# A change to a kernel

A Trainium2 kernel in Tile. Each change is traced through the code before it is run; then its result is given, and at the end why.

## The inputs

From the reference program:

~~~python
D_MODEL = 1024
BATCH = 1
SEQ = 512
DEPTH = 2
GRID_W = 64
CTX_LEN = 256
ROPE_THETA = 10000.0
NORM_EPS = 1e-6
SUBLN_EPS = 1e-5
LN_EPS = 1e-5
Q_BLOCK = 128
A_GROUPS = 8
A_WIDTH = D_MODEL // 2
A_GROUP_DIM = A_WIDTH // A_GROUPS
A_CHUNK = 128
B_HEADS = 4
B_HEAD_DIM = 64
B_V_DIM = 2 * B_HEAD_DIM
B_WIDTH = B_HEADS * B_V_DIM
B_QK = B_HEADS * 2 * B_HEAD_DIM
EVEN_IN = 3 * A_WIDTH + 2 * B_QK + 2 * B_WIDTH
EVEN_MIX = A_WIDTH + B_WIDTH
EVEN_SPLITS = (A_WIDTH, 2 * A_WIDTH, 3 * A_WIDTH, 3 * A_WIDTH + B_QK,
               3 * A_WIDTH + 2 * B_QK, 3 * A_WIDTH + 2 * B_QK + B_WIDTH)
C_HEADS = 8
C_NOPE = 128
C_ROPE = 64
C_V = 128
C_Q_RANK = 256
C_KV_RANK = 128
C_WIDTH = C_HEADS * C_V
ODD_IN = C_Q_RANK + C_KV_RANK + C_ROPE + C_WIDTH
ODD_SPLITS = (C_Q_RANK, C_Q_RANK + C_KV_RANK, C_Q_RANK + C_KV_RANK + C_ROPE)
N_EVEN = (DEPTH + 1) // 2
N_ODD = DEPTH // 2
kernel_name = 'hybrid_gmlp_diffattn_mla_prefix_dit'
F32 = jnp.float32
~~~

The reference program's inputs, by name, type and shape:

~~~text
x: float32 [1, 512, 1024]
c: float32 [1, 1024]
ctx: float32 [1, 256, 1024]
c_ctx: float32 [1024]
norm_w: float32 [2, 1024]
ada_w: float32 [2, 1024, 3072]
ada_b: float32 [2, 3072]
even_w_in: float32 [1, 1024, 3584]
a_ws: float32 [1, 8, 128, 128]
a_bs: float32 [1, 8, 128]
a_ln_w: float32 [1, 512]
a_ln_b: float32 [1, 512]
b_lq1: float32 [1, 64]
b_lk1: float32 [1, 64]
b_lq2: float32 [1, 64]
b_lk2: float32 [1, 64]
b_subln_w: float32 [1, 128]
even_w_out: float32 [1, 1024, 1024]
odd_w_in: float32 [1, 1024, 1472]
c_q_norm_w: float32 [1, 256]
c_wq_b: float32 [1, 256, 1536]
c_kv_norm_w: float32 [1, 128]
c_wkv_b: float32 [1, 128, 2048]
odd_w_out: float32 [1, 1024, 1024]
final_w: float32 [1024]
~~~

## The kernel

This version passes the check below.

~~~python
import math
from contextlib import ExitStack
import numpy as np
import concourse.bass as bass
import concourse.tile as tile
from concourse import mybir
from concourse.masks import make_identity
from concourse._compat import with_exitstack
F32 = mybir.dt.float32
F32R = mybir.dt.float32r
AF = mybir.ActivationFunctionType
ALU = mybir.AluOpType
AX = mybir.AxisListType
PSUM = bass.MemoryType.PSUM
P = 128
D = 1024
NL = 512
NC_ = 256
NT = 768
LAM_INIT = 0.8 - 0.6 * math.exp(-0.3 * 0)
ROT = [i ^ 16 for i in range(32)]
KP0, KP1 = 3, 2
C_SCALE = 192.0 ** -0.5
@with_exitstack
def tile_backbone(ctx: ExitStack, tc: tile.TileContext, a: dict, out: bass.AP):
    nc = tc.nc
    PE, ACT, DVE, POOL, SP = nc.tensor, nc.scalar, nc.vector, nc.gpsimd, nc.sync
    cst = ctx.enter_context(tc.tile_pool(name="cst", bufs=1))
    wp = ctx.enter_context(tc.tile_pool(name="wp", bufs=4))
    sp = ctx.enter_context(tc.tile_pool(name="sp", bufs=2))
    ps_mm = ctx.enter_context(tc.tile_pool(name="ps_mm", bufs=2, space=PSUM))
    ps_s = ctx.enter_context(tc.tile_pool(name="ps_s", bufs=2, space=PSUM))
    ps_t = ctx.enter_context(tc.tile_pool(name="ps_t", bufs=2, space=PSUM))
    n_ = [0]
    def nm(s):
        n_[0] += 1
        return f"{s}_{n_[0]}"
    def pool(name, side):
        return tc.alloc_tile_pool(name=name, bufs=1, side=side, reuse_waits="tile")
    def til(pl, shape, dt, tag, bufs=1):
        return pl.tile(shape, dt, tag=tag, name=nm(tag), bufs=bufs)
    def mm_ps():
        return ps_mm.tile([P, 512], F32, tag="mm", name=nm("mm"))
    def tr_ps():
        return ps_t.tile([P, 512], F32, tag="tr", name=nm("tr"))
    def small(n=8):
        return sp.tile([P, n], F32, tag=f"s{n}", name=nm("s"), bufs=12 if n == 8 else 2)
    def split(src, h, l, scale=None, eng=None):
        if scale is None:
            ACT.activation(h, src, AF.Copy)
            (eng or DVE).tensor_tensor(l, src, h.bitcast(F32), op=ALU.subtract)
        else:
            ACT.activation(h, src, AF.Copy, scale=scale)
            DVE.scalar_tensor_tensor(l, src, scale, h.bitcast(F32), op0=ALU.mult, op1=ALU.subtract)
    def silu2(dst, src):
        ACT.activation(dst, src, AF.Tanh, scale=0.5)
        DVE.scalar_tensor_tensor(dst, dst, 1.0, src, op0=ALU.add, op1=ALU.mult)
    def mm3(ps, lhs, rhs, first, last):
        (lh, ll), (rh, rl) = lhs, rhs
        PE.matmul(ps, lh, rh, start=first, stop=False)
        PE.matmul(ps, lh, rl, start=False, stop=False)
        PE.matmul(ps, ll, rh, start=False, stop=last)
    def const(name, shape):
        t = cst.tile(shape, F32, name=name + "_sb")
        SP.dma_start(t, a[name])
        return t
    cvec = const("cvec", [P, 8, 2])
    p_xt = pool("xt", "left")
    p_mix = pool("mix", "left")
    p_in = pool("in", "right")
    def load_ada(pl, ch, q, bufs):
        w = til(pl, [P, 4, 512], F32, "ada", bufs)
        SP.dma_start(w, a["ada"][ch, q].rearrange("p (k n) -> p k n", k=4))
        return w
    adaw = [[load_ada(p_in, 0, q, 5) for q in range(2)]]
    xq = []
    for j in range(4):
        t = til(p_in, [P, 6, 256], F32, "x", 4)
        SP.dma_start(t, a["x"][j])
        xq.append(t)
    adab = const("adab", [P, 2, 6, 4])
    normw = const("normw", [P, 2, 8])
    ident = cst.tile([P, P], F32, name="ident")
    make_identity(nc, ident)
    ones = cst.tile([P, 1], F32, name="ones")
    DVE.memset(ones, 1.0)
    mhalf = cst.tile([P, 32], F32, name="mhalf")
    DVE.memset(mhalf, -0.5)
    def rsqrt(dst, src, n):
        POOL.tensor_tensor(dst, src, mhalf[:, :n], op=ALU.pow)
    csil = cst.tile([P, 8, 2], F32, name="csil")
    ACT.activation(csil, cvec, AF.Silu)
    AD = cst.tile([P, 2, 6, 4, 2], F32, name="AD")
    gT = cst.tile([P, 2, 8, 2], F32, name="gT")
    def shift_of(li, kt, v):
        return AD[:, li, kt // 2, kt % 2, v:v + 1]
    def ada_acc(acc, w, kts, nv, first):
        for i, kt in enumerate(kts):
            for v in range(nv):
                if first and i == 0:
                    DVE.tensor_scalar(acc[:, v, :], w[:, i, :], csil[:, kt, v:v + 1], None, op0=ALU.mult)
                else:
                    DVE.scalar_tensor_tensor(acc[:, v, :], w[:, i, :], csil[:, kt, v:v + 1], acc[:, v, :],
                                             op0=ALU.mult, op1=ALU.add)
    pick = cst.tile([P, 2, 2], F32, name="pick")
    DVE.memset(pick, 0.0)
    for v in range(2):
        DVE.memset(pick[:, v, v:v + 1], 1.0)
    def ada_finish(pl, li, j, acc, nv, w=None, kts=()):
        ps = tr_ps()
        for i, kt in enumerate(kts):
            PE.matmul(ps[:2, :], csil[:, kt, :], w[:, i, :], start=i == 0, stop=False)
        for v in range(nv):
            PE.matmul(ps[:2, :], pick[:, v, :], acc[:, v, :], start=v == 0 and not kts, stop=v == nv - 1)
        r = til(pl, [2, 512], F32, "adar", 2)
        ACT.activation(r, ps[:2, :], AF.Copy)
        ps = tr_ps()
        for b in range(4):
            PE.transpose(ps[:, 2 * b:2 * b + 2], r[:, b * P:(b + 1) * P], ident[:2, :2])
        DVE.tensor_tensor(AD[:, li, j, :, :nv], ps[:, :8].rearrange("p (b v) -> p b v", v=2)[:, :, :nv],
                          adab[:, li, j, :].unsqueeze(2).to_broadcast([P, 4, nv]), op=ALU.add)
        if j < 4:
            DVE.scalar_tensor_tensor(gT[:, li, 2 * j:2 * j + 2, :], AD[:, li, j, 2:4, :], 1.0,
                                     normw[:, li, 2 * j:2 * j + 2].unsqueeze(2).to_broadcast([P, 2, 2]),
                                     op0=ALU.add, op1=ALU.mult)
    def ada_start(j, ws):
        kp = KP0 if j == 0 else KP1
        acc = til(p_in, [P, 2, 512], F32, "acc", 2)
        ada_acc(acc, ws[0][:, kp:, :], range(kp, 4), 2, True)
        ada_acc(acc, ws[1], range(4, 8), 2, False)
        ada_finish(p_in, 0, j, acc, 2, ws[0], range(kp))
    def ada_later(li, j, nv):
        acc = til(p_ad, [P, 2, 512], F32, "acc")
        for q in range(4):
            w = til(p_ad, [P, 2, 512], F32, "ada", 3)
            SP.dma_start(w, a["ada"][6 * li + j, q // 2].rearrange("p (k n) -> p k n", k=4)[:, 2 * (q % 2):2 * (q % 2) + 2])
            ada_acc(acc, w, (2 * q, 2 * q + 1), nv, q == 0)
        ada_finish(p_ad, li, j, acc, nv)
    def gate_rows(g, li, v):
        for j in range(2):
            ps = tr_ps()
            for b in range(4):
                PE.transpose(ps[:, b * P:(b + 1) * P], AD[:, li, 4 + j, b, v:v + 1].to_broadcast([P, P]), ident)
            DVE.tensor_scalar(g[:, j * 512:(j + 1) * 512], ps, 0.5, None, op0=ALU.mult)
    def ssq_quarter(xt, acc, j, t0, n):
        for t in range(t0, t0 + n):
            jk = sp.tile([P, 256], F32, tag="junk", name=nm("junk"))
            ACT.activation(jk, xt[:, t, :], AF.Square, accum_out=acc[:, t * 4 + j:t * 4 + j + 1])
    def rstd_of(acc, t0, n):
        s = small(8)
        DVE.tensor_reduce(s[:, :n], acc[:, t0 * 4:(t0 + n) * 4].rearrange("p (t j) -> p t j", j=4), axis=AX.X, op=ALU.add)
        r = small(8)
        DVE.tensor_scalar(s[:, :n], s[:, :n], 1.0 / D, 1e-6, op0=ALU.mult, op1=ALU.add)
        rsqrt(r[:, :n], s[:, :n], n)
        return r
    def rows_of(pl, r, n):
        rb = til(pl, [P, n * P], F32, f"rb{n}")
        ps = tr_ps()
        for t in range(n):
            PE.transpose(ps[:, t * P:(t + 1) * P], r[:, t:t + 1].to_broadcast([P, P]), ident)
        DVE.tensor_copy(rb, ps[:, :n * P])
        return rb
    def modulate(pl, li, xt, j, rb, xh, xl, v):
        t0, n = ((0, 4), (4, 2))[v]
        cols = slice(t0 * P, (t0 + n) * P)
        for i in range(2):
            kt = 2 * j + i
            ps = tr_ps()
            for t in range(n):
                PE.transpose(ps[:, t * P:(t + 1) * P], xt[:, t0 + t, i * P:(i + 1) * P], ident)
            m = til(pl, [P, NL], F32, "xm", 2)[:, :n * P]
            DVE.scalar_tensor_tensor(m, ps[:, :n * P], gT[:, li, kt, v:v + 1], rb, op0=ALU.mult, op1=ALU.mult)
            ACT.activation(xh[:, i, cols], m, AF.Identity, bias=shift_of(li, kt, v), scale=1.0)
            DVE.scalar_tensor_tensor(xl[:, i, cols], m, shift_of(li, kt, v), xh[:, i, cols].bitcast(F32),
                                     op0=ALU.add, op1=ALU.subtract)
    def load_w(src, pl=None, nb=0, eng=POOL, tags=("wo", "wo")):
        raw = wp.tile([P, 1024], F32, tag="raw", name=nm("wr"), bufs=2)
        SP.dma_start(raw, src)
        if pl is None:
            h, l = (wp.tile([P, 1024], F32R, tag="w" + s, name=nm("w" + s)) for s in "hl")
        else:
            h, l = (til(pl, [P, 1024], F32R, t, nb) for t in tags)
        split(raw, h, l, eng=eng)
        return h, l
    def load_w256(srcs, pl=None, nb=0, eng=POOL):
        return [[x.rearrange("p (k n) -> p k n", k=4) for x in load_w(s, pl, nb, eng)] for s in srcs]
    def proj_tok(XT, w, pairs, evac):
        for p in pairs:
            ps = mm_ps().rearrange("p (i n) -> p i n", i=2)
            for i in range(2):
                t = 2 * p + i
                for kt in range(8):
                    XH, XL = XT[kt // 2]
                    s = (slice(None), kt % 2, slice(t * P, (t + 1) * P))
                    wh, wl = w[kt // 4]
                    mm3(ps[:, i, :], (XH[s], XL[s]), (wh[:, kt % 4, :], wl[:, kt % 4, :]), kt == 0, kt == 7)
            evac(p, ps)
    def proj_feat(XT, w, spans):
        h, l = (x.rearrange("p (k n) -> p k n", k=8) for x in w)
        res = []
        for t0, n in spans:
            ps = mm_ps()
            for kt in range(8):
                XH, XL = XT[kt // 2]
                s = (slice(None), kt % 2, slice(t0, t0 + n))
                mm3(ps[:, :n], (h[:, kt, :], l[:, kt, :]), (XH[s], XL[s]), kt == 0, kt == 7)
            res.append(ps[:, :n])
        return res
    SPANS = ((0, NL), (NL, NC_))
    def rope(pl, raw, dst):
        sh = til(pl, [P, NL], F32, "sh")
        DVE.stream_shuffle(sh, raw, ROT)
        POOL.tensor_tensor(dst, raw, cos, op=ALU.mult)
        POOL.tensor_tensor(sh, sh, sin, op=ALU.mult)
        DVE.tensor_tensor(dst, dst, sh, op=ALU.add)
    def half(r0):
        return slice(r0, r0 + 64)
    def stack_q(pl, q, n):
        qs = til(pl, [P, 2, n], F32R, "qs", 2)
        for m in range(2):
            a_, b_ = half(64 * m), half(64 - 64 * m)
            ACT.activation(qs[a_, m, :], q[a_, :n], AF.Copy)
            DVE.tensor_tensor(qs[b_, m, :], q[a_, :n], qs[a_, m, :].bitcast(F32), op=ALU.subtract)
        return qs
    def softmax_exp(S, e, sm, col, K):
        nmx = small(8)
        v = S if K == NT else S[:, :1, :]
        w = 384 if K == NT else 256
        DVE.tensor_reduce(nmx[:, :1], v[:, :, :w], axis=AX.XY, op=ALU.max, negate=True)
        ACT.activation(e.rearrange("p (c k) -> p c k", k=w), v[:, :, :w], AF.Exp, bias=nmx[:, :1],
                       scale=1.0, accum_out=sm[:, col:col + 1])
    def s_chunks(K):
        return ((0, 0, 384), (1, 384, 384)) if K == NT else ((0, NL, 256),)
    ada_start(0, adaw[0])
    acc = small(24)
    for j in range(4):
        ssq_quarter(xq[j], acc, j, 0, 4)
        for t in (4, 5):
            jk = til(p_in, [P, 256], F32, "jk")
            DVE.scalar_tensor_tensor(jk, xq[j][:, t, :], 1.0, xq[j][:, t, :], op0=ALU.mult, op1=ALU.mult,
                                     accum_out=acc[:, t * 4 + j:t * 4 + j + 1])
    rb = [rows_of(p_in, rstd_of(acc, t0, n), n) for t0, n in ((0, 4), (4, 2))]
    wch = a["ew"]
    avb = [mm_ps() for _ in range(2)]
    for _ in range(2):
        S = ps_s.tile([P, 2, 512], F32, tag="S", name=nm("S"))
        avb += [S[:, c, :] for c in range(2)]
    XT = [tuple(til(p_xt, [P, 2, NT], F32R, f"x{s}{j}") for s in "hl") for j in range(4)]
    for j in range(4):
        xh, xl = XT[j]
        for v in range(2):
            modulate(p_in, 0, xq[j], j, rb[v], xh, xl, v)
        wh, wl = (x.rearrange("p (k n) -> p k n", k=2) for x in load_w(wch[j]))
        if j < 3:
            adaw.append([load_ada(p_in, j + 1, q, 5) for q in range(2)])
            ada_start(j + 1, adaw[j + 1])
        for t in range(6):
            for i in range(2):
                s = (slice(None), i, slice(t * P, (t + 1) * P))
                mm3(avb[t], (xh[s], xl[s]), (wh[:, i, :], wl[:, i, :]), j == 0 and i == 0, j == 3 and i == 1)
    p_in.release()
    p_a = pool("pa", "right")
    p_ad = pool("ad", "right")
    cos = const("cos", [P, NL])
    sin = const("sin", [P, NL])
    absT = const("absT", [P, 8])
    subw = const("subw", [P, 1])
    lqk = const("lqk", [P, 4, 64])
    lnwb = til(p_a, [P, 2, 512], F32, "lnwb")
    SP.dma_start(lnwb, a["lnwb"])
    DVE.tensor_scalar(subw, subw, 1.0 - LAM_INIT, None, op0=ALU.mult)
    gav = [til(p_a, [P, 512], F32, "gav", 6) for _ in range(6)]
    for t in range(6):
        ACT.activation(gav[t], avb[t], AF.Gelu)
    for j in range(2):
        ada_later(0, 4 + j, 2)
    au = [til(p_mix, [P, 6, 256], F32, "au", 2) for _ in range(2)]
    for b in range(2):
        def ev(p, ps, b=b):
            ACT.activation(au[b][:, 2 * p:2 * p + 2, :], ps, AF.Gelu)
        proj_tok(XT, load_w256(wch[4 + 2 * b:6 + 2 * b]), range(3), ev)
    vnh, vnl = (til(p_a, [P, 6, 512], F32R, "vn" + s) for s in "hl")
    mv = til(p_a, [P, 6, 2], F32, "mv")
    for t in range(6):
        st = small(8)
        DVE.bn_stats(st[:, :6], gav[t])
        DVE.bn_aggr(mv[:, t, :], st[:, :6])
    lrs = small(8)
    lva = small(8)
    DVE.tensor_scalar(lva[:, :6], mv[:, :, 1], 1e-5, None, op0=ALU.add)
    rsqrt(lrs[:, :6], lva[:, :6], 6)
    for t in range(6):
        v = gav[t]
        DVE.tensor_scalar(v, v, mv[:, t, 0:1], lrs[:, t:t + 1], op0=ALU.subtract, op1=ALU.mult)
        DVE.tensor_tensor(v, v, lnwb[:, 0, :], op=ALU.mult)
        DVE.tensor_tensor(v, v, lnwb[:, 1, :], op=ALU.add)
        split(v, vnh[:, t, :], vnl[:, t, :])
    wsh, wsl = (x.rearrange("p (g n) -> p g n", g=8) for x in load_w(a["wsT"], p_a, 2))
    for g in range(8):
        ps = mm_ps()
        o = ps[:, :384].rearrange("p (t n) -> p t n", t=6)
        s = (slice(None), slice(None), slice(g * 64, (g + 1) * 64))
        mm3(o, (wsh[:, g, :], wsl[:, g, :]), (vnh[s], vnl[s]), True, True)
        u = au[g // 4][:, :, (g % 4) * 64:(g % 4 + 1) * 64]
        DVE.scalar_tensor_tensor(u, o, absT[:, g:g + 1], u,
                                 op0=ALU.add, op1=ALU.mult)
    for j in range(4):
        ada_later(1, j, 2)
    for j in range(2):
        ada_later(1, 4 + j, 1)
    for b in range(2):
        def ev(p, ps, b=b):
            z = sp.tile([P, 2, 256], F32, tag="z", name=nm("z"))
            ACT.activation(z, ps, AF.Silu)
            POOL.tensor_tensor(au[b][:, 2 * p:2 * p + 2, :], au[b][:, 2 * p:2 * p + 2, :], z, op=ALU.mult)
        proj_tok(XT, load_w256(wch[8 + 2 * b:10 + 2 * b]), range(3), ev)
    p_ad.release()
    p_a.release()
    p_b = pool("pb", "right")
    nlam = cst.tile([P, 1], F32, name="nlam")
    lpr = sp.tile([P, 2, 64], F32, tag="junk", name="lpr")
    DVE.tensor_tensor(lpr, lqk[:, 0::2, :], lqk[:, 1::2, :], op=ALU.mult)
    lsum = small(8)
    DVE.tensor_reduce(lsum[:, :2], lpr, axis=AX.X, op=ALU.add)
    ob = []
    def diff_head(h, V):
        qr = til(p_b, [P, NT], F32, "qr", 2)
        raw = til(p_b, [P, NL], F32, "rw")
        pl, pc = proj_feat(XT, load_w(wch[16 + 2 * h]), SPANS)
        evac = ACT.activation(raw, pl, AF.Copy, scale=0.125)
        if h == 0:
            with tc.issue_after(evac.ins):
                ACT.activation(lsum[:, 2:4], lsum[:, :2], AF.Exp)
            DVE.tensor_tensor(nlam, lsum[:, 3:4], lsum[:, 2:3], op=ALU.subtract)
            DVE.tensor_scalar(nlam, nlam, -LAM_INIT, None, op0=ALU.add)
        ACT.activation(qr[:, NL:], pc, AF.Copy, scale=0.125)
        rope(p_b, raw, qr[:, :NL])
        QS = stack_q(p_b, qr, NT)
        kr = til(p_b, [P, NT], F32, "qr", 2)
        raw = til(p_b, [P, NL], F32, "rw")
        pl, pc = proj_feat(XT, load_w(wch[17 + 2 * h]), SPANS)
        ACT.activation(raw, pl, AF.Copy)
        ACT.activation(kr[:, NL:], pc, AF.Copy)
        rope(p_b, raw, kr[:, :NL])
        KS = til(p_b, [P, 2, NT], F32R, "ks", 2)
        KL = til(p_b, [P, NT], F32R, "kl", 2)
        for m in range(2):
            a_, b_ = half(64 * m), half(64 - 64 * m)
            ACT.activation(KS[a_, m, :], kr[a_, :], AF.Copy)
            ACT.activation(KS[b_, m, :], kr[a_, :], AF.Copy)
            DVE.tensor_tensor(KL[a_, :], kr[a_, :], KS[a_, m, :].bitcast(F32), op=ALU.subtract)
        rr = small(8)
        for pair in range(3):
            K = NT if pair < 2 else NC_
            kts = list(range(6)) if pair < 2 else [4, 5]
            es = []
            for i in range(2):
                qt = 2 * pair + i
                e0, e1 = (til(p_b, [P, K], F32, "e", 6) for _ in range(2))
                sm = small(8)
                for m in range(2):
                    S = ps_s.tile([P, 2, 512], F32, tag="S", name=nm("S"))
                    for c, k0, n in s_chunks(K):
                        PE.matmul(S[:, c, :n], QS[:, m, qt * P:(qt + 1) * P], KS[:, m, k0:k0 + n], start=True, stop=False)
                        PE.matmul(S[:, c, :n], QS[half(64 * m), m, qt * P:(qt + 1) * P], KL[half(64 * m), k0:k0 + n],
                                  start=False, stop=True)
                    softmax_exp(S, (e0, e1)[m], sm, m, K)
                DVE.reciprocal(rr[:, qt:qt + 1], sm[:, 0:1])
                w1 = small(8)
                DVE.reciprocal(w1[:, 0:1], sm[:, 1:2])
                DVE.scalar_tensor_tensor(w1[:, 1:2], sm[:, 0:1], nlam, w1[:, 0:1], op0=ALU.mult, op1=ALU.mult)
                DVE.scalar_tensor_tensor(e0, e1, w1[:, 1:2], e0, op0=ALU.mult, op1=ALU.add)
                es.append(e0)
            ah, al = [], []
            for j in range(len(kts) // 2):
                ps = tr_ps()
                for i in range(2):
                    for q in range(2):
                        PE.transpose(ps[:, i * 256 + q * P:i * 256 + (q + 1) * P],
                                     es[q][:, (2 * j + i) * P:(2 * j + i + 1) * P], ident)
                pv = ps.rearrange("p (i n) -> p i n", i=2)
                ah.append(til(p_b, [P, 2, 256], F32R, "ah", 4))
                al.append(til(p_b, [P, 2, 256], F32R, "al", 4))
                split(pv, ah[j], al[j])
            ps = tr_ps()
            for j, kt in enumerate(kts):
                s = (slice(None), kt, slice((h % 2) * P, (h % 2 + 1) * P))
                mm3(ps[:, :256], (V[0][s], V[1][s]), (ah[j // 2][:, j % 2, :], al[j // 2][:, j % 2, :]), j == 0, j == len(kts) - 1)
            ACT.activation(ob[h // 2][:, h % 2, pair * 256:(pair + 1) * 256], ps[:, :256], AF.Copy)
        o = ob[h // 2][:, h % 2, :]
        sq = til(p_b, [P, NT], F32, "e", 6)
        ACT.activation(sq, o, AF.Square)
        ps = tr_ps()
        for t in range(6):
            PE.matmul(ps[:, t:t + 1], sq[:, t * P:(t + 1) * P], ones, start=True, stop=True)
        r = small(8)
        rq = small(8)
        DVE.tensor_tensor(rq[:, :6], rr[:, :6], rr[:, :6], op=ALU.mult)
        DVE.scalar_tensor_tensor(r[:, :6], ps[:, :6], 1.0 / 128, rq[:, :6], op0=ALU.mult, op1=ALU.mult)
        DVE.tensor_scalar(r[:, :6], r[:, :6], 1e-5, None, op0=ALU.add)
        rsqrt(r[:, :6], r[:, :6], 6)
        DVE.tensor_tensor(r[:, :6], r[:, :6], rr[:, :6], op=ALU.mult)
        for t0, n in ((0, 4), (4, 2)):
            ps = tr_ps()
            for t in range(n):
                PE.transpose(ps[:, t * P:(t + 1) * P], r[:, t0 + t:t0 + t + 1].to_broadcast([P, P]), ident)
            s = slice(t0 * P, (t0 + n) * P)
            DVE.scalar_tensor_tensor(o[:, s], o[:, s], subw, ps[:, :n * P], op0=ALU.mult, op1=ALU.mult)
    for hp in range(2):
        V = tuple(til(p_b, [P, 6, 256], F32R, "v", 3) for _ in range(2))
        def ev(p, ps, V=V):
            split(ps, V[0][:, 2 * p:2 * p + 2, :], V[1][:, 2 * p:2 * p + 2, :])
        proj_tok(XT, load_w256(wch[12 + 2 * hp:14 + 2 * hp]), range(3), ev)
        ob.append(til(p_mix, [P, 2, NT], F32, "ob", 2))
        for h in (2 * hp, 2 * hp + 1):
            diff_head(h, V)
    p_b.release()
    p_res = pool("res", "right")
    p_mt = pool("mt", "right")
    MT = [None] * 4
    xres = []
    for hp in range(2):
        MT[2 + hp] = tuple(til(p_mt, [P, 2, NT], F32R, "mt", 8) for _ in range(2))
        for i in range(2):
            h = 2 * hp + i
            o = ob[hp][:, i, :]
            for (t0, n), ps in zip(SPANS, proj_feat(XT, load_w(wch[24 + h]), SPANS)):
                z = sp.tile([P, 512], F32, tag="z", name=nm("z"))
                silu2(z[:, :n], ps)
                POOL.tensor_tensor(o[:, t0:t0 + n], o[:, t0:t0 + n], z[:, :n], op=ALU.mult)
            split(o, MT[2 + hp][0][:, i, :], MT[2 + hp][1][:, i, :])
    for b in range(2):
        MT[b] = tuple(til(p_mt, [P, 2, NT], F32R, "mt", 8) for _ in range(2))
        for i in range(2):
            for t0, n in ((0, 4), (4, 2)):
                ps = tr_ps()
                for t in range(n):
                    PE.transpose(ps[:, t * P:(t + 1) * P], au[b][:, t0 + t, i * P:(i + 1) * P], ident)
                s = slice(t0 * P, (t0 + n) * P)
                split(ps[:, :n * P], MT[b][0][:, i, s], MT[b][1][:, i, s], scale=2.0)
    for j in range(4):
        t = til(p_res, [P, 6, 256], F32, "xr", 4)
        SP.dma_start(t, a["x"][j])
        xres.append(t)
    acc = small(24)
    p_mix.release()
    p_xt.release()
    p_wo = pool("wo", "right")
    gate0 = [til(p_wo, [P, D], F32, "gate", 2) for _ in range(2)]
    for v in range(2):
        gate_rows(gate0[v], 0, v)
    def even_out(j, w, pairs):
        def ev(p, ps):
            y = sp.tile([P, 2, 256], F32, tag="z", name=nm("y"))
            g = gate0[p // 2][:, j * 256:(j + 1) * 256].unsqueeze(1).to_broadcast([P, 2, 256])
            DVE.tensor_tensor(y, ps, g, op=ALU.mult)
            x_ = xres[j][:, 2 * p:2 * p + 2, :]
            POOL.tensor_tensor(x_, x_, y, op=ALU.add)
            ssq_quarter(xres[j], acc, j, 2 * p, 2)
        proj_tok(MT, w, pairs, ev)
    for j in range(2):
        even_out(j, load_w256(a["ewo"][2 * j:2 * j + 2], eng=DVE), range(3))
    wo = [load_w256(a["ewo"][2 * j:2 * j + 2], p_wo, 8, DVE) for j in (2, 3)]
    for j in (2, 3):
        even_out(j, wo[j - 2], range(2))
    p_xt = pool("xt1", "left")
    p_n = pool("n1", "left")
    XT = [tuple(til(p_xt, [P, 2, NT], F32R, f"x{s}{j}") for s in "hl") for j in range(4)]
    wod = []
    for c in range(4):
        raw = wp.tile([P, 2, 448], F32, tag="raw", name=nm("wr"), bufs=2)
        SP.dma_start(raw, a["owa"][c].rearrange("p (k n) -> p k n", n=448))
        h, l = (wp.tile([P, 2, 448], F32R, tag="w" + s, name=nm("w" + s)) for s in "hl")
        split(raw, h, l, eng=POOL)
        wod.append((h, l))
    for v, (t0, n) in enumerate(((0, 4), (4, 2))):
        if v == 1:
            for j in (2, 3):
                even_out(j, wo[j - 2], range(2, 3))
        rb = rows_of(p_n, rstd_of(acc, t0, n), n)
        for j in range(4):
            modulate(p_n, 1, xres[j], j, rb, *XT[j], v)
    p_n.release()
    p_wo.release()
    p_mt.release()
    p_ol = pool("ol", "right")
    p_r = pool("r1", "left")
    cqw = const("cqw", [P, 2])
    ckw = const("ckw", [P, 1])
    cr = til(p_r, [P, 6, 448], F32, "cr")
    krt = til(p_r, [P, NT], F32, "krt")
    Vp = tuple(til(p_ol, [P, 6, P], F32R, f"vp{s}") for s in "hl")
    Kp = tuple(til(p_ol, [P, NT], F32R, f"kp{s}") for s in "hl")
    KR = tuple(til(p_ol, [P, NT], F32R, f"kr{s}") for s in "hl")
    CQ = [tuple(til(p_ol, [P, NL], F32R, f"cq{s}{i}") for s in "hl") for i in range(2)]
    def low_rank(t0, n, c0, banks):
        for kt in range(8):
            XH, XL = XT[kt // 2]
            wh, wl = wod[kt // 2]
            for t in range(n):
                s = (slice(None), kt % 2, slice((t0 + t) * P, (t0 + t + 1) * P))
                mm3(banks[t][:, c0:448], (XH[s], XL[s]), (wh[:, kt % 2, c0:], wl[:, kt % 2, c0:]), kt == 0, kt == 7)
        cut = 0 if c0 == 0 else 256
        cq, ckv, kr = cr[:, :, :256], cr[:, :, 256:384], cr[:, :, 384:448]
        st = small(8)
        for t in range(n):
            DVE.tensor_copy(cr[:, t0 + t, cut:], banks[t][:, cut:448])
            jk = sp.tile([P, 256], F32, tag="junk", name=nm("junk"))
            ACT.activation(jk[:, :P], ckv[:, t0 + t, :], AF.Square, accum_out=st[:, t:t + 1])
            if c0 == 0:
                jk = sp.tile([P, 256], F32, tag="junk", name=nm("junk"))
                ACT.activation(jk, cq[:, t, :], AF.Square, accum_out=st[:, n + t:n + t + 1])
        m = 2 * n if c0 == 0 else n
        DVE.tensor_scalar(st[:, :n], st[:, :n], 1.0 / 128, 1e-6, op0=ALU.mult, op1=ALU.add)
        if c0 == 0:
            DVE.tensor_scalar(st[:, n:m], st[:, n:m], 1.0 / 256, 1e-6, op0=ALU.mult, op1=ALU.add)
        rsqrt(st[:, :m], st[:, :m], m)
        for t in range(n):
            DVE.tensor_scalar(ckv[:, t0 + t, :], ckv[:, t0 + t, :], st[:, t:t + 1], None, op0=ALU.mult)
        if c0 == 0:
            for t in range(n):
                DVE.tensor_scalar(cq[:, t, :], cq[:, t, :], st[:, n + t:n + t + 1], C_SCALE, op0=ALU.mult, op1=ALU.mult)
            for i in range(2):
                ps = tr_ps()
                for t in range(4):
                    PE.transpose(ps[:, t * P:(t + 1) * P], cq[:, t, i * P:(i + 1) * P], ident)
                split(ps, CQ[i][0], CQ[i][1], scale=cqw[:, i:i + 1])
        split(ckv[:, t0:t0 + n, :], Vp[0][:, t0:t0 + n, :], Vp[1][:, t0:t0 + n, :])
        s = slice(t0 * P, (t0 + n) * P)
        ps = tr_ps()
        for t in range(n):
            PE.transpose(ps[:, t * P:(t + 1) * P], ckv[:, t0 + t, :], ident)
        split(ps[:, :n * P], Kp[0][:, s], Kp[1][:, s], scale=ckw)
        ps = tr_ps()
        for t in range(n):
            PE.transpose(ps[:64, t * P:(t + 1) * P], kr[:, t0 + t, :], ident)
        ACT.activation(krt[:64, s], ps[:64, :n * P], AF.Copy)
        DVE.tensor_copy(krt[64:, s], ps[:64, :n * P])
        if c0 == 0:
            krr = til(p_r, [P, NL], F32, "krr")
            rope(p_r, krt[:, s], krr)
            split(krr, KR[0][:, s], KR[1][:, s])
        else:
            split(krt[:, s], KR[0][:, s], KR[1][:, s])
    S = [ps_s.tile([P, 2, 512], F32, tag="S", name=nm("S")) for _ in range(2)]
    low_rank(0, 4, 0, [s_[:, c, :] for s_ in S for c in range(2)])
    low_rank(4, 2, 192, [mm_ps(), mm_ps()])
    zT = []
    def head_gates(hs):
        for h in hs:
            if h % 2 == 0:
                zT.append(til(p_ol, [P, 2, NL], F32, "zT", 4))
            w = load_w(a["owz"][h], p_ol, 2, eng=DVE, tags=(("qs", "qs"), ("qn", "qn"))[h]) if h < 2 else load_w(a["owz"][h], eng=DVE)
            (ps,) = proj_feat(XT, w, SPANS[:1])
            silu2(zT[h // 2][:, h % 2, :], ps)
    head_gates(range(2))
    wqT = [til(p_ol, [P, 4, 256], F32, "zT", 4) for _ in range(2)]
    for i in range(2):
        SP.dma_start(wqT[i], a["wqT"][i].rearrange("p (h n) -> p h n", h=4))
    wkT = til(p_ol, [P, 8, P], F32, "zT", 4)
    SP.dma_start(wkT, a["wkT"].rearrange("p (h n) -> p h n", h=8))
    WQ = []
    for i in range(2):
        WQ.append(tuple(til(p_ol, [P, 8, P], F32R, f"wqk{s}{i}") for s in "hl"))
        for hq in range(2):
            ps = mm_ps()
            for k in range(4):
                h = 4 * hq + k
                PE.matmul(ps[:, k * P:(k + 1) * P], wqT[h // 4][:, h % 4, i * P:(i + 1) * P], wkT[:, h, :],
                          start=True, stop=True)
            pv = ps.rearrange("p (k n) -> p k n", k=4)
            split(pv, WQ[i][0][:, 4 * hq:4 * hq + 4, :], WQ[i][1][:, 4 * hq:4 * hq + 4, :])
    p_r.release()
    head_gates(range(2, 6))
    wv = tuple(x.rearrange("p (h n) -> p h n", h=8) for x in load_w(a["wv"], eng=DVE))
    wqr = tuple(x.rearrange("p (k n) -> p k n", k=2) for x in load_w(a["wqr"], eng=DVE))
    def rope_queries(hp):
        ps = mm_ps()
        for i in range(2):
            s = (slice(None), i, slice(hp * P, (hp + 1) * P))
            mm3(ps, (wqr[0][s], wqr[1][s]), CQ[i], i == 0, i == 1)
        raw = til(sp, [P, NL], F32, "z", 2)
        ACT.activation(raw, ps, AF.Copy)
        qrt = til(p_ol, [P, NL], F32, "qr")
        rope(p_ol, raw, qrt)
        return stack_q(p_ol, qrt, NL)
    def latent_queries(h):
        ps = mm_ps()
        for i in range(2):
            mm3(ps, (WQ[i][0][:, h, :], WQ[i][1][:, h, :]), CQ[i], i == 0, i == 1)
        QN = til(p_ol, [P, 2, NL], F32R, "qn", 2)
        split(ps, QN[:, 0, :], QN[:, 1, :])
        return QN
    QRs = [rope_queries(0)]
    QNs = [latent_queries(0)]
    head_gates((6, 7))
    p_xt.release()
    p_mc = pool("mc", "left")
    p_c2 = pool("pc2", "left")
    MC = [tuple(til(p_mc, [P, 2, NL], F32R, "mc", 8) for _ in range(2)) for _ in range(4)]
    for h in range(8):
        m = h % 2
        if m == 0 and h < 6:
            QRs.append(rope_queries(h // 2 + 1))
        if h < 7:
            QNs.append(latent_queries(h + 1))
        QR, QN = QRs[h // 2], QNs[h]
        osp = til(p_c2, [P, 2, NL], F32R, "op", 1)
        for pair in range(2):
            es = []
            for q in range(2):
                qs = slice((2 * pair + q) * P, (2 * pair + q + 1) * P)
                S = ps_s.tile([P, 2, 512], F32, tag="S", name=nm("S"))
                for c, k0, n in s_chunks(NT):
                    ks = slice(k0, k0 + n)
                    o = S[:, c, :n]
                    PE.matmul(o, QR[:, m, qs], KR[0][:, ks], start=True, stop=False)
                    PE.matmul(o, QR[half(64 * m), m, qs], KR[1][half(64 * m), ks], start=False, stop=False)
                    mm3(o, (QN[:, 0, qs], QN[:, 1, qs]), (Kp[0][:, ks], Kp[1][:, ks]), False, True)
                e = til(p_c2, [P, NT], F32, "e", 5)
                sm = small(8)
                softmax_exp(S, e, sm, 0, NT)
                r = small(8)
                DVE.reciprocal(r[:, :1], sm[:, :1])
                ACT.activation(e, e, AF.Copy, scale=r[:, :1])
                es.append(e)
            ah, al = [], []
            for j in range(3):
                ps = tr_ps()
                for i in range(2):
                    for q in range(2):
                        PE.transpose(ps[:, i * 256 + q * P:i * 256 + (q + 1) * P],
                                     es[q][:, (2 * j + i) * P:(2 * j + i + 1) * P], ident)
                pv = ps.rearrange("p (i n) -> p i n", i=2)
                ah.append(til(p_c2, [P, 2, 256], F32R, "ah", 4))
                al.append(til(p_c2, [P, 2, 256], F32R, "al", 4))
                split(pv, ah[j], al[j])
            ps = tr_ps()
            for kt in range(6):
                mm3(ps[:, :256], (Vp[0][:, kt, :], Vp[1][:, kt, :]), (ah[kt // 2][:, kt % 2, :], al[kt // 2][:, kt % 2, :]), kt == 0, kt == 5)
            s = slice(pair * 256, (pair + 1) * 256)
            split(ps[:, :256], osp[:, 0, s], osp[:, 1, s], scale=ckw)
        ps = tr_ps()
        mm3(ps, (wv[0][:, h, :], wv[1][:, h, :]), (osp[:, 0, :], osp[:, 1, :]), True, True)
        y = sp.tile([P, 512], F32, tag="z", name=nm("y"))
        DVE.tensor_tensor(y, ps, zT[h // 2][:, h % 2, :], op=ALU.mult)
        split(y, MC[h // 2][0][:, h % 2, :NL], MC[h // 2][1][:, h % 2, :NL])
    p_c2.release()
    p_ol.release()
    p_wo = pool("wo1", "right")
    gate1, finw = (til(p_wo, [P, D], F32, "gate", 2) for _ in range(2))
    gate_rows(gate1, 1, 0)
    SP.dma_start(finw, a["finw"])
    acc = small(24)
    yt = [til(p_wo, [P, D], F32, "yt", 4) for _ in range(4)]
    def odd_out(j, w, ts):
        c = slice(j * 256, (j + 1) * 256)
        for t in ts:
            ps = mm_ps()[:, :256]
            for h in range(8):
                MH, ML = MC[h // 2]
                s = (slice(None), h % 2, slice(t * P, (t + 1) * P))
                wh, wl = w[h // 4]
                mm3(ps, (MH[s], ML[s]), (wh[:, h % 4, :], wl[:, h % 4, :]), h == 0, h == 7)
            x_ = xres[j][:, t, :]
            y = sp.tile([P, 256], F32, tag="z", name=nm("y"))
            DVE.tensor_tensor(y, ps, gate1[:, c], op=ALU.mult)
            DVE.tensor_tensor(x_, x_, y, op=ALU.add)
            jk = sp.tile([P, 256], F32, tag="junk", name=nm("junk"))
            ACT.activation(jk, x_, AF.Square, accum_out=acc[:, t * 4 + j:t * 4 + j + 1])
            (POOL if j < 2 else DVE).tensor_tensor(yt[t][:, c], x_, finw[:, c], op=ALU.mult)
    odd_out(0, load_w256(a["owo"][0:2]), range(4))
    wo = [load_w256(a["owo"][2 * j:2 * j + 2], p_wo, 12, DVE) for j in range(1, 4)]
    odd_out(1, wo[0], range(4))
    for t in range(4):
        for j in (2, 3):
            odd_out(j, wo[j - 1], (t,))
        rs = rstd_of(acc, t, 1)
        DVE.tensor_scalar(yt[t][:, :640], yt[t][:, :640], rs[:, :1], None, op0=ALU.mult)
        ACT.activation(yt[t][:, 640:], yt[t][:, 640:], AF.Copy, scale=rs[:, :1])
        SP.dma_start(out[t * P:(t + 1) * P, :], yt[t])
    p_wo.release()
    p_mc.release()
    p_res.release()
def _rope_tables():
    inv = np.float32(10000.0) ** (-np.arange(0, 32, 2, dtype=np.float32) / np.float32(32))
    tok = np.arange(NL)
    ang_r = (tok // 64).astype(np.float32)[:, None] * inv[None, :]
    ang_c = (tok % 64).astype(np.float32)[:, None] * inv[None, :]
    ang = np.concatenate([ang_r, ang_r, ang_c, ang_c], axis=-1)
    sign = np.where((np.arange(64) % 32) < 16, -1.0, 1.0).astype(np.float32)
    cos, sin = np.cos(ang).astype(np.float32), np.sin(ang).astype(np.float32) * sign
    return np.ascontiguousarray(np.tile(cos.T, (2, 1))), np.ascontiguousarray(np.tile(sin.T, (2, 1)))
def _chunks(w, cols, nk):
    K, N = w.shape
    v = w.reshape(K // (P * nk), nk, P, N // cols, cols)
    return v.transpose(3, 0, 2, 1, 4).reshape(-1, P, nk * cols)
def _layout(i):
    A = {k: np.asarray(v) for k, v in i.items()}
    r = {}
    x = np.concatenate([A["x"][0], A["ctx"][0]], 0)
    r["x"] = x.reshape(6, P, 4, 256).transpose(2, 1, 0, 3)
    c = np.stack([A["c"][0], A["c_ctx"]], 0)
    r["cvec"] = c.reshape(2, 8, P).transpose(2, 1, 0)
    r["normw"] = A["norm_w"].reshape(2, 8, P).transpose(2, 0, 1)
    ada, adab = [], []
    for li in range(2):
        for j in range(4):
            cols = np.r_[j * 256:(j + 1) * 256, D + j * 256:D + (j + 1) * 256]
            ada.append(_chunks(A["ada_w"][li][:, cols], 512, 4))
            adab.append(A["ada_b"][li][cols])
        for j in range(2):
            cols = slice(2 * D + j * 512, 2 * D + (j + 1) * 512)
            ada.append(_chunks(A["ada_w"][li][:, cols], 512, 4))
            adab.append(A["ada_b"][li][cols])
    r["ada"] = np.stack(ada)
    r["adab"] = np.stack(adab).reshape(2, 6, 4, P).transpose(3, 0, 1, 2)
    r["cos"], r["sin"] = _rope_tables()
    r["absT"] = A["a_bs"][0].T
    r["subw"] = A["b_subln_w"][0][:, None]
    lqk = np.stack([A["b_lq1"][0], A["b_lk1"][0], A["b_lq2"][0], A["b_lk2"][0]])
    r["lqk"] = np.broadcast_to(lqk, (P, 4, 64))
    r["lnwb"] = np.broadcast_to(np.stack([A["a_ln_w"][0], A["a_ln_b"][0]]), (P, 2, 512))
    w = A["even_w_in"][0]
    au, av, az = w[:, :512], w[:, 512:1024], w[:, 1024:1536]
    bq, bk, bv, bz = w[:, 1536:2048], w[:, 2048:2560], w[:, 2560:3072], w[:, 3072:]
    qk = np.stack([_chunks(bq, 128, 8), _chunks(bk, 128, 8)], 1).reshape(8, P, 1024)
    r["ew"] = np.concatenate([_chunks(av, 512, 2), _chunks(au, 256, 4), _chunks(az, 256, 4), _chunks(bv, 256, 4),
                              qk, _chunks(bz, 128, 8)])
    r["wsT"] = A["a_ws"][0].transpose(2, 0, 1).reshape(P, 1024)
    r["ewo"] = _chunks(A["even_w_out"][0], 256, 4)
    o = A["odd_w_in"][0]
    owa = o[:, :448].reshape(8, P, 448).transpose(1, 0, 2)
    r["owa"] = owa.reshape(P, 4, 896).transpose(1, 0, 2)
    r["owz"] = _chunks(o[:, 448:], 128, 8)
    wq = A["c_wq_b"][0].reshape(256, 8, 192)
    r["wqT"] = wq[:, :, :128].transpose(2, 1, 0).reshape(P, 2, 1024).transpose(1, 0, 2)
    r["wqr"] = wq[:, :, 128:].reshape(2, P, 512).transpose(1, 0, 2).reshape(P, 1024)
    wkv = A["c_wkv_b"][0].reshape(128, 8, 256)
    r["wkT"] = wkv[:, :, :128].transpose(2, 1, 0).reshape(P, 1024)
    r["wv"] = wkv[:, :, 128:].reshape(P, 1024)
    r["cqw"] = A["c_q_norm_w"][0].reshape(2, P).T
    r["ckw"] = A["c_kv_norm_w"][0][:, None]
    r["owo"] = _chunks(A["odd_w_out"][0], 256, 4)
    r["finw"] = np.broadcast_to(A["final_w"], (P, D))
    return {k: np.ascontiguousarray(v, dtype=np.float32) for k, v in r.items()}
def kernel(**inputs):
    import concourse.bacc as bacc
    from concourse.bass_utils import run_bass_kernel_spmd
    arrays = _layout(inputs)
    nc = bacc.Bacc("TRN2", target_bir_lowering=False, num_devices=1, dynamic_dma_scratch_size=1024)
    aps = {k: nc.dram_tensor("in_" + k, v.shape, F32, kind="ExternalInput").ap() for k, v in arrays.items()}
    out = nc.dram_tensor("out_dram", (NL, D), F32, kind="ExternalOutput").ap()
    with tile.TileContext(nc) as tc:
        tile_backbone(tc, aps, out)
    r = run_bass_kernel_spmd(nc, [{"in_" + k: v for k, v in arrays.items()}], core_ids=[0])
    return np.asarray(r.results[0]["out_dram"]).reshape(1, NL, D)
~~~

## The check

Each version is built for the chip and then run in the instruction-level simulator with its race detector on. The run must end, and the outputs must be finite and agree with the reference within bounds. A version can fail by a data race, a semaphore race, a deadlock, NaN or inf, wrong values, a read of memory that it has not written, or a refusal by the build. The simulator fills memory that was never written with NaN and refuses most reads of bytes that still belong to an earlier tile. Tile gives a tile its slot at its first write; tiles of one tag take their slots in the order in which the code first writes them, while other ready work may be reordered; a deadlock over slots is found when the kernel is built.

## Change 1, to the kernel above

~~~diff
--- before.py
+++ after.py
@@ -19,14 +19,21 @@
 NT = 768
 LAM_INIT = 0.8 - 0.6 * math.exp(-0.3 * 0)
 ROT = [i ^ 16 for i in range(32)]
-KP0, KP1 = 3, 2
+KP0 = 4
+KP1 = 1
+RA = 4
+RB = 2
+RG = 3
+RL = 2
+WA = 1
+WB = 0
 C_SCALE = 192.0 ** -0.5
 @with_exitstack
 def tile_backbone(ctx: ExitStack, tc: tile.TileContext, a: dict, out: bass.AP):
     nc = tc.nc
     PE, ACT, DVE, POOL, SP = nc.tensor, nc.scalar, nc.vector, nc.gpsimd, nc.sync
     cst = ctx.enter_context(tc.tile_pool(name="cst", bufs=1))
-    wp = ctx.enter_context(tc.tile_pool(name="wp", bufs=4))
+    wp = ctx.enter_context(tc.tile_pool(name="wp", bufs=3))
     sp = ctx.enter_context(tc.tile_pool(name="sp", bufs=2))
     ps_mm = ctx.enter_context(tc.tile_pool(name="ps_mm", bufs=2, space=PSUM))
     ps_s = ctx.enter_context(tc.tile_pool(name="ps_s", bufs=2, space=PSUM))
@@ -65,6 +72,7 @@
         SP.dma_start(t, a[name])
         return t
     cvec = const("cvec", [P, 8, 2])
+    p_bg = pool("bg", "left")
     p_xt = pool("xt", "left")
     p_mix = pool("mix", "left")
     p_in = pool("in", "right")
@@ -73,13 +81,21 @@
         SP.dma_start(w, a["ada"][ch, q].rearrange("p (k n) -> p k n", k=4))
         return w
     adaw = [[load_ada(p_in, 0, q, 5) for q in range(2)]]
-    xq = []
-    for j in range(4):
-        t = til(p_in, [P, 6, 256], F32, "x", 4)
-        SP.dma_start(t, a["x"][j])
-        xq.append(t)
     adab = const("adab", [P, 2, 6, 4])
     normw = const("normw", [P, 2, 8])
+    xq = [til(p_in, [P, 6, 256], F32, "x", 4) for _ in range(4)]
+    def load_x(t0, n):
+        for j in range(4):
+            SP.dma_start(xq[j][:, t0:t0 + n, :], a["x"][j][:, t0:t0 + n, :])
+    def load_raw(src):
+        raw = wp.tile([P, 1024], F32, tag="raw", name=nm("wr"), bufs=2)
+        SP.dma_start(raw, src)
+        return raw
+    load_x(0, 4)
+    wch = a["ew"]
+    w0 = load_raw(wch[0])
+    adaw.append([load_ada(p_in, 1, q, 5) for q in range(2)])
+    load_x(4, 2)
     ident = cst.tile([P, P], F32, name="ident")
     make_identity(nc, ident)
     ones = cst.tile([P, 1], F32, name="ones")
@@ -106,14 +122,18 @@
     DVE.memset(pick, 0.0)
     for v in range(2):
         DVE.memset(pick[:, v, v:v + 1], 1.0)
-    def ada_finish(pl, li, j, acc, nv, w=None, kts=()):
+    def ada_rows(acc, nv, w=None, kts=()):
         ps = tr_ps()
         for i, kt in enumerate(kts):
             PE.matmul(ps[:2, :], csil[:, kt, :], w[:, i, :], start=i == 0, stop=False)
         for v in range(nv):
             PE.matmul(ps[:2, :], pick[:, v, :], acc[:, v, :], start=v == 0 and not kts, stop=v == nv - 1)
-        r = til(pl, [2, 512], F32, "adar", 2)
-        ACT.activation(r, ps[:2, :], AF.Copy)
+        if len(kts) == KP0:
+            DVE.tensor_copy(acc[:2, 0, :], ps[:2, :])
+        else:
+            ACT.activation(acc[:2, 0, :], ps[:2, :], AF.Copy)
+    def ada_cols(li, j, acc, nv):
+        r = acc[:2, 0, :]
         ps = tr_ps()
         for b in range(4):
             PE.transpose(ps[:, 2 * b:2 * b + 2], r[:, b * P:(b + 1) * P], ident[:2, :2])
@@ -127,15 +147,26 @@
         kp = KP0 if j == 0 else KP1
         acc = til(p_in, [P, 2, 512], F32, "acc", 2)
         ada_acc(acc, ws[0][:, kp:, :], range(kp, 4), 2, True)
-        ada_acc(acc, ws[1], range(4, 8), 2, False)
-        ada_finish(p_in, 0, j, acc, 2, ws[0], range(kp))
-    def ada_later(li, j, nv):
-        acc = til(p_ad, [P, 2, 512], F32, "acc")
-        for q in range(4):
-            w = til(p_ad, [P, 2, 512], F32, "ada", 3)
-            SP.dma_start(w, a["ada"][6 * li + j, q // 2].rearrange("p (k n) -> p k n", k=4)[:, 2 * (q % 2):2 * (q % 2) + 2])
-            ada_acc(acc, w, (2 * q, 2 * q + 1), nv, q == 0)
-        ada_finish(p_ad, li, j, acc, nv)
+        ada_acc(acc, ws[1], range(4, 8), 2, kp == 4)
+        ada_rows(acc, 2, ws[0], range(kp))
+        ada_cols(0, j, acc, 2)
+    def ada_chunks():
+        for li, j, nv in [(0, 4, 2), (0, 5, 2)] + [(1, j, 2) for j in range(4)] + [(1, 4, 1), (1, 5, 1)]:
+            acc = til(p_bg, [P, 2, 512], F32, "acc")
+            for kt in range(8):
+                w = til(p_bg, [P, 1, 512], F32, "ada", 3)
+                SP.dma_start(w, a["ada"][6 * li + j, kt // 4].rearrange("p (k n) -> p k n", k=4)[:, kt % 4:kt % 4 + 1])
+                ada_acc(acc, w, (kt,), nv, kt == 0)
+                yield
+            ada_rows(acc, nv)
+            yield
+            ada_cols(li, j, acc, nv)
+            yield
+    ada_rest = ada_chunks()
+    rate = [0]
+    def behind(n):
+        for _ in range(n):
+            next(ada_rest, None)
     def gate_rows(g, li, v):
         for j in range(2):
             ps = tr_ps()
@@ -174,8 +205,10 @@
             DVE.scalar_tensor_tensor(xl[:, i, cols], m, shift_of(li, kt, v), xh[:, i, cols].bitcast(F32),
                                      op0=ALU.add, op1=ALU.subtract)
     def load_w(src, pl=None, nb=0, eng=POOL, tags=("wo", "wo")):
-        raw = wp.tile([P, 1024], F32, tag="raw", name=nm("wr"), bufs=2)
-        SP.dma_start(raw, src)
+        raw = load_raw(src)
+        behind(rate[0])
+        return split_w(raw, pl, nb, eng, tags)
+    def split_w(raw, pl=None, nb=0, eng=POOL, tags=("wo", "wo")):
         if pl is None:
             h, l = (wp.tile([P, 1024], F32R, tag="w" + s, name=nm("w" + s)) for s in "hl")
         else:
@@ -233,14 +266,41 @@
         return ((0, 0, 384), (1, 384, 384)) if K == NT else ((0, NL, 256),)
     ada_start(0, adaw[0])
     acc = small(24)
+    def ssq_vector(j, t):
+        jk = til(p_in, [P, 256], F32, "jk", 2)
+        DVE.scalar_tensor_tensor(jk, xq[j][:, t, :], 1.0, xq[j][:, t, :], op0=ALU.mult, op1=ALU.mult,
+                                 accum_out=acc[:, t * 4 + j:t * 4 + j + 1])
     for j in range(4):
-        ssq_quarter(xq[j], acc, j, 0, 4)
-        for t in (4, 5):
-            jk = til(p_in, [P, 256], F32, "jk")
-            DVE.scalar_tensor_tensor(jk, xq[j][:, t, :], 1.0, xq[j][:, t, :], op0=ALU.mult, op1=ALU.mult,
-                                     accum_out=acc[:, t * 4 + j:t * 4 + j + 1])
-    rb = [rows_of(p_in, rstd_of(acc, t0, n), n) for t0, n in ((0, 4), (4, 2))]
-    wch = a["ew"]
+        ssq_quarter(xq[j], acc, j, 0, 3)
+        ssq_vector(j, 3)
+    rs = [rstd_of(acc, 0, 4)]
+    w0 = split_w(w0)
+    for j in range(4):
+        ssq_quarter(xq[j], acc, j, 4, 1)
+        ssq_vector(j, 5)
+    rs.append(rstd_of(acc, 4, 2))
+    def modulate_in(j, v, xh, xl):
+        t0, n = ((0, 4), (4, 2))[v]
+        cols = slice(t0 * P, (t0 + n) * P)
+        for t in range(n):
+            x_ = xq[j][:, t0 + t, :]
+            if t % 2 and j == 0:
+                DVE.tensor_scalar(x_, x_, rs[v][:, t:t + 1], None, op0=ALU.mult)
+            else:
+                ACT.activation(x_, x_, AF.Copy, scale=rs[v][:, t:t + 1])
+        for i in range(2):
+            kt = 2 * j + i
+            ps = tr_ps()[:, :n * P]
+            for t in range(n):
+                PE.transpose(ps[:, t * P:(t + 1) * P], xq[j][:, t0 + t, i * P:(i + 1) * P], ident)
+            m = til(p_in, [P, NL], F32, "xm", 2)[:, :n * P]
+            g = gT[:, 0, kt, v:v + 1]
+            ACT.activation(xh[:, i, cols], ps, AF.Identity, bias=shift_of(0, kt, v), scale=g)
+            if j == 0 and v == 0:
+                DVE.tensor_scalar(m, ps, g, shift_of(0, kt, v), op0=ALU.mult, op1=ALU.add)
+            else:
+                ACT.activation(m, ps, AF.Identity, bias=shift_of(0, kt, v), scale=g)
+            DVE.tensor_tensor(xl[:, i, cols], m, xh[:, i, cols].bitcast(F32), op=ALU.subtract)
     avb = [mm_ps() for _ in range(2)]
     for _ in range(2):
         S = ps_s.tile([P, 2, 512], F32, tag="S", name=nm("S"))
@@ -249,10 +309,11 @@
     for j in range(4):
         xh, xl = XT[j]
         for v in range(2):
-            modulate(p_in, 0, xq[j], j, rb[v], xh, xl, v)
-        wh, wl = (x.rearrange("p (k n) -> p k n", k=2) for x in load_w(wch[j]))
+            modulate_in(j, v, xh, xl)
+        wh, wl = (x.rearrange("p (k n) -> p k n", k=2) for x in (load_w(wch[j]) if j else w0))
         if j < 3:
-            adaw.append([load_ada(p_in, j + 1, q, 5) for q in range(2)])
+            if j:
+                adaw.append([load_ada(p_in, j + 1, q, 5) for q in range(2)])
             ada_start(j + 1, adaw[j + 1])
         for t in range(6):
             for i in range(2):
@@ -260,7 +321,6 @@
                 mm3(avb[t], (xh[s], xl[s]), (wh[:, i, :], wl[:, i, :]), j == 0 and i == 0, j == 3 and i == 1)
     p_in.release()
     p_a = pool("pa", "right")
-    p_ad = pool("ad", "right")
     cos = const("cos", [P, NL])
     sin = const("sin", [P, NL])
     absT = const("absT", [P, 8])
@@ -272,13 +332,6 @@
     gav = [til(p_a, [P, 512], F32, "gav", 6) for _ in range(6)]
     for t in range(6):
         ACT.activation(gav[t], avb[t], AF.Gelu)
-    for j in range(2):
-        ada_later(0, 4 + j, 2)
-    au = [til(p_mix, [P, 6, 256], F32, "au", 2) for _ in range(2)]
-    for b in range(2):
-        def ev(p, ps, b=b):
-            ACT.activation(au[b][:, 2 * p:2 * p + 2, :], ps, AF.Gelu)
-        proj_tok(XT, load_w256(wch[4 + 2 * b:6 + 2 * b]), range(3), ev)
     vnh, vnl = (til(p_a, [P, 6, 512], F32R, "vn" + s) for s in "hl")
     mv = til(p_a, [P, 6, 2], F32, "mv")
     for t in range(6):
@@ -295,7 +348,13 @@
         DVE.tensor_tensor(v, v, lnwb[:, 0, :], op=ALU.mult)
         DVE.tensor_tensor(v, v, lnwb[:, 1, :], op=ALU.add)
         split(v, vnh[:, t, :], vnl[:, t, :])
-    wsh, wsl = (x.rearrange("p (g n) -> p g n", g=8) for x in load_w(a["wsT"], p_a, 2))
+    rate[0] = RA
+    au = [til(p_mix, [P, 6, 256], F32, "au", 2) for _ in range(2)]
+    for b in range(2):
+        def ev(p, ps, b=b):
+            ACT.activation(au[b][:, 2 * p:2 * p + 2, :], ps, AF.Gelu)
+        proj_tok(XT, load_w256(wch[4 + 2 * b:6 + 2 * b], eng=(POOL, DVE)[WA]), range(3), ev)
+    wsh, wsl = (x.rearrange("p (g n) -> p g n", g=8) for x in load_w(a["wsT"], p_a, 2, (POOL, DVE)[WA]))
     for g in range(8):
         ps = mm_ps()
         o = ps[:, :384].rearrange("p (t n) -> p t n", t=6)
@@ -304,17 +363,13 @@
         u = au[g // 4][:, :, (g % 4) * 64:(g % 4 + 1) * 64]
         DVE.scalar_tensor_tensor(u, o, absT[:, g:g + 1], u,
                                  op0=ALU.add, op1=ALU.mult)
-    for j in range(4):
-        ada_later(1, j, 2)
-    for j in range(2):
-        ada_later(1, 4 + j, 1)
     for b in range(2):
         def ev(p, ps, b=b):
             z = sp.tile([P, 2, 256], F32, tag="z", name=nm("z"))
             ACT.activation(z, ps, AF.Silu)
             POOL.tensor_tensor(au[b][:, 2 * p:2 * p + 2, :], au[b][:, 2 * p:2 * p + 2, :], z, op=ALU.mult)
-        proj_tok(XT, load_w256(wch[8 + 2 * b:10 + 2 * b]), range(3), ev)
-    p_ad.release()
+        proj_tok(XT, load_w256(wch[8 + 2 * b:10 + 2 * b], eng=(POOL, DVE)[WB]), range(3), ev)
+    rate[0] = RB
     p_a.release()
     p_b = pool("pb", "right")
     nlam = cst.tile([P, 1], F32, name="nlam")
@@ -414,6 +469,7 @@
         ob.append(til(p_mix, [P, 2, NT], F32, "ob", 2))
         for h in (2 * hp, 2 * hp + 1):
             diff_head(h, V)
+    rate[0] = RG
     p_b.release()
     p_res = pool("res", "right")
     p_mt = pool("mt", "right")
@@ -487,6 +543,7 @@
     p_r = pool("r1", "left")
     cqw = const("cqw", [P, 2])
     ckw = const("ckw", [P, 1])
+    rate[0] = RL
     cr = til(p_r, [P, 6, 448], F32, "cr")
     krt = til(p_r, [P, NT], F32, "krt")
     Vp = tuple(til(p_ol, [P, 6, P], F32R, f"vp{s}") for s in "hl")
@@ -617,7 +674,7 @@
                     PE.matmul(o, QR[:, m, qs], KR[0][:, ks], start=True, stop=False)
                     PE.matmul(o, QR[half(64 * m), m, qs], KR[1][half(64 * m), ks], start=False, stop=False)
                     mm3(o, (QN[:, 0, qs], QN[:, 1, qs]), (Kp[0][:, ks], Kp[1][:, ks]), False, True)
-                e = til(p_c2, [P, NT], F32, "e", 5)
+                e = til(p_c2, [P, NT], F32, "e", 4)
                 sm = small(8)
                 softmax_exp(S, e, sm, 0, NT)
                 r = small(8)
@@ -682,6 +739,7 @@
     p_wo.release()
     p_mc.release()
     p_res.release()
+    p_bg.release()
 def _rope_tables():
     inv = np.float32(10000.0) ** (-np.arange(0, 32, 2, dtype=np.float32) / np.float32(32))
     tok = np.arange(NL)
~~~

### Trace

1. Hunks in order.
 - Constants: `KP0 = 4`, `KP1 = 1`, rates RA=4, RB=2, RG=3, RL=2, `WA = 1`, `WB = 0`. Pool `wp` goes from `bufs=4` to `bufs=3`, which governs every `wp` tag without its own `bufs`.
 - New pool `bg`, left, under `xt`.
 - x loads split by token range, first weight loaded early as `w0`, `adaw[1]` loaded early.
 - `ada_finish` becomes `ada_rows` plus `ada_cols`; tag `adar` goes and the row result goes into `acc[:2, 0, :]`.
 - `ada_later` becomes generator `ada_chunks`, with tags `acc` (1) and `ada` (3) in `p_bg`, stepped by `behind` in `load_w`.
 - `load_w` splits into `load_raw`, `behind`, `split_w`.
 - Head: sums of squares redistributed, `jk` 2 bufs, `modulate_in` replaces `modulate` and `rb` for layer 0.
 - `p_ad` removed, `au` projections moved after the layer norm, weight-split engines selected.
 - Tag `e` in `p_c2` goes from 5 to 4. `p_bg.release()` last.

2. `ada_start(0)`: kp=4, so `ada_acc(acc, ws[0][:, 4:, :], range(4, 4), ...)` makes an empty slice and runs no trip. No instruction sees that slice; whether forming it is accepted is not printed. The second call has `first = kp == 4`, so kt=4 takes `tensor_scalar` and writes acc before any accumulate. PE covers kt 0..3 from `ws[0]` with `start=i == 0`, then the pick matmuls have `start=False`. All eight kt are covered. For j≥1, kp=1: PE does kt 0, DVE does 1..7, first at kt=1. Closed.

3. Does the row copy destroy acc while it is read? `ada_rows` writes `acc[:2, 0, :]` after the pick matmuls that read `acc[:, v, :]`; Tile tracks this WAR. `ada_cols` transposes the same two rows under the same tile. Writers and readers agree, and partitions 0..1 match the PSUM source.

4. Are the deferred AD columns written before use? One chunk is 8+1+1=10 yields, and eight chunks make 80.
 - RA: four `au` loads, `wsT`, four `az` loads = 9 × 4 = 36.
 - RB: V takes 2 per hp, q/k takes 2 per head: 4+8 = 12 × 2 = 24, total 60.
 - RG: four `bz` loads × 3 = 12, total 72.
 `gate_rows(gate0[v], 0, v)` needs the first 20 steps, traced by then. The two `even_out` `load_w256` calls add 4 × 3 = 12, passing 80. Layer-1 `modulate` needs 60, and `gate_rows(gate1, 1, 0)` needs chunk (1,4) with v=0 only. All are written earlier in the code. `next(ada_rest, None)` is harmless once exhausted.

5. Background slots: `acc` has one buffer, and the next chunk's acc is first written after the previous `ada_cols` has been traced. `ada` with 3 slots holds one live tile per step. `tr_ps` calls inside `behind` occur in `load_w`, where no caller holds an unfinished `tr` bank. Closed.

6. `modulate_in`: for j=0, v=0, t=0..3, x is scaled in place by `rs[0][:, t:t+1]`, after the squares have read it. Transposes then read scaled x; xh = g·ps + shift rounded, m the same in fp32, xl = m − xh. The maths equals the old form, with rstd per token applied before the transpose. `rs` comes from `small(8)`. Later `small` calls before the last use: s and r of the second `rstd_of`, within 12 slots. Squares cover t=0,1,2 (ACT), 3 (DVE), 4 (ACT), 5 (DVE). All 24 acc columns are written.

7. Early `w0`: two raw slots. `w0` takes one, freed by `split_w(w0)` before `load_w(wch[1])`. `wh`/`wl` hold one pair. Closed. Early ada tiles: 2+2=4 of 5; j=1 loads two more for chunk 2, after those of j=0 are consumed. Closed.

8. Space. Common: wp 2·4096 + 6·4096 = 32768; bg 4096+6144 = 10240; sp 2048+4096+384+192 = 6720; cst, padded to 32 bytes, 6880. Sum 56608.
 - Low-rank phase: res 24576, ol 79872, xt1 49152, r1 17920 = 171520. Total 228128.
 - Gate/output phase: 24576+49152+40960+49152+7168 = 171008. Total 227616.
 - Attention C: ol 79872, res 24576, mc 32768, pc2 32768 = 169984. Total 226592.
 The Trainium skill's SBUF page gives 224 KiB active = 229376 bytes. Taking the kernel's `dynamic_dma_scratch_size=1024` off leaves 228352, and the largest total is under it by 224 bytes. It fits if the scratch is that size per partition.

9. `e` with 4 slots in `p_c2`: each pair keeps two, so two pairs fit. Closed.

10. Which tiles rely on the default of `wp`? `load_w` without a pool takes one `wh` and one `wl`. `load_w256` holds two pairs. Late on, `wv`, `wqr` and one head-gate pair live together: exactly 3. The remaining user is the `wod` loop, untouched by the diff: `for c in range(4):` ... `h, l = (wp.tile([P, 2, 448], F32R, tag="w" + s, ...) for s in "hl")`, then `wod.append((h, l))`. No `bufs` is given, so each tag has 3 slots and four tiles are kept.

11. Can `wod[0]` be freed before `wod[3]` is written? Its readers are `wh, wl = wod[kt // 2]` in `low_rank(0, 4, 0, ...)` at kt=0,1 and again in `low_rank(4, 2, 192, ...)`. With c=0,1,2 in slots 0,1,2, the first write of c=3 (`ACT.activation(h, src, AF.Copy)`) needs a slot. Every one of the earlier three tiles still has readers in the second `low_rank`. The release of `wod[0]` needs that second call's kt=0,1 matmuls.

12. Might the second call's kt=0,1 matmuls run ahead of the first call? All are PE instructions, and the second uses `mm_ps()` banks, so kt=0,1 there do not by data alone depend on `wod[3]`. But releases and slots follow trace order: the write of c=3 is traced before both calls, and it would need later-traced matmuls to run first. Even under free reordering those need XT columns 512..767, from `modulate(..., v=1)`, traced after the loop. That modulate needs `even_out(..., range(2, 3))`, whose weights are in `p_wo`; this is not itself a cycle.

13. Correction to step 12: a cycle must be shown for the real order. Engine queues execute in order. On ACT, the c=3 split waits for release of `wod[0]`. Work ready elsewhere may pass it only if the scheduler places it first. The second `low_rank` also needs `XT` from pool `xt1`, and `p_r`/`p_ol` tiles start after `p_n`, `p_wo` and `p_mt` are released; none of these needs `wod[3]`. The next writers of tag `wh` come after c=3 in trace order. The matmuls at kt=0,1 of the second call write `mm` banks. Those matmuls accumulate in groups whose kt=6,7 need `wod[3]`, which is no obstacle at kt=0,1. So an escape exists only if the scheduler hoists the second call's matmuls past the first call's stalled kt=6,7. The first call's kt=0..5 are ready, and its kt=6,7 are blocked. With instructions held in per-engine order the PE queue stops there, and the cycle closes: c=3 split → release of `wod[0]` → second-call matmuls → first-call kt=6 → c=3 split. The passing code's four slots match four kept pairs exactly.

14. The lasting fault is step 11's slot shortage, caught at build. The empty slice of step 2 and the 224-byte margin of step 8 are lesser doubts that would show as a refusal. The only way past the shortage is the hoist named in step 13. The forecast is a deadlock over the `wh`/`wl` slots.

Verdict before the run: it deadlocks (chance of passing: 14 in 100).

### Result

The version passed the check.

## Why change 1 passed

A near version read memory that it had not written, or went out of bounds:

~~~text
RuntimeError: Attempt to read data for sbuf tensor acc_10_130 (id: 25) accessed memory that's uninitialized
~~~

From that version to this one (the hunks that bear on the fault; 8 others are left out):

~~~diff
--- before.py
+++ after.py
@@ -140,6 +148,7 @@
         acc = til(p_in, [P, 2, 512], F32, "acc", 2)
         ada_acc(acc, ws[0][:, kp:, :], range(kp, 4), 2, True)
-        ada_acc(acc, ws[1], range(4, 8), 2, False)
-        ada_finish(p_in, 0, j, acc, 2, ws[0], range(kp))
+        ada_acc(acc, ws[1], range(4, 8), 2, kp == 4)
+        ada_rows(acc, 2, ws[0], range(kp))
+        ada_cols(0, j, acc, 2)
     def ada_chunks():
         for li, j, nv in [(0, 4, 2), (0, 5, 2)] + [(1, j, 2) for j in range(4)] + [(1, 4, 1), (1, 5, 1)]:
~~~

Two places could break.

**First chunk.** With `KP0 = 4`, `ada_acc(acc, ws[0][:, kp:, :], range(kp, 4), 2, True)` runs no trip, so its `True` initialises nothing. The first write of `acc` is then at kt=4. `ada_acc(acc, ws[1], range(4, 8), 2, kp == 4)` makes that write a `tensor_scalar`, which does not read `acc`. The near version passed `False` there. Its KP0 is not printed, but the message implies 4, since with a smaller value the first call would initialise `acc`. Its kt=4 instruction was then `scalar_tensor_tensor` with `acc[:, v, :]` as an input, and the message reports uninitialized `acc_10_130`. For j≥1, kp is 1 and the first call initialises. The rule comes from the code and the message.

**Slots.** `wod` keeps four pairs in three slots per tag. The fourth waits for the kt=0,1 matmuls of `low_rank(4, 2, 192, [mm_ps(), mm_ps()])`. These need XT, `wod[0]` and free `mm` banks, and nothing from `wod[3]`. Their banks differ from the first call's S banks. They are ready work that may be placed before the stalled kt=6,7. The rule is the check's: first writes within a tag keep code order, while other ready work may be reordered. The build found no cycle. That the scheduler used this placement is likely, since no schedule is printed.

On a chip. No chip run of this version is shown, and a pass in the simulator leaves that open.

The trace in hindsight. Step 13 went wrong. Step 12 had listed what the second call's kt=0,1 matmuls need and found no cycle. Step 13 then said "With instructions held in per-engine order the PE queue stops there". It assumed without checking that the PE queue follows the order of the code. The queue executes in order, but the scheduler chooses that order, and the check states that ready work may be reordered.

`low_rank(0, 4, 0, [s_[:, c, :] for s_ in S for c in range(2)])` uses S banks and the second call uses `mm_ps()`, so no tag order ties their matmuls. No edge from first-call kt=6 to second-call kt=0 exists. Step 12's claim that "releases and slots follow trace order" holds for first writes within one tag, but it was false for releases in the same way, and step 14 rested on both. Step 4 also erred, without effect on the verdict: `gate_rows(gate1, 1, 0)` reads `AD[:, li, 4 + j, b, v:v + 1]` for both j, so it needs chunks (1,4) and (1,5), which the 80 steps cover.

Step 2 correctly closed the near version's fault. Step 8's totals recount to the same bytes, and the build found room.

To carry over. When a tag gets fewer slots than the tiles kept, draw the wait from the blocked first write to the readers that free the slot, using data, slot, same-tag and pool edges and any order that the kernel adds itself, such as `tc.issue_after`; code order on one engine alone is not an edge before scheduling. When a split of an accumulation can leave its first part empty, check that the initialising flag moves to the next part.
